# A change to a kernel

A Trainium2 kernel in raw Bass. Each change is traced through the code before it is run; then its result is given, and at the end why.

## The inputs

From the reference program:

~~~python
D_MODEL = 1024
BATCH = 1
SEQ = 1024
DEPTH = 1
DEC_BATCH = 8
DEC_SEQ = 1
PAST_LEN = 1024
PAGE_SIZE = 128
HEAD_DIM = 64
A_HEADS = 8
A_KV_HEADS = 4
A_GROUP = A_HEADS // A_KV_HEADS
D_ATTN = A_HEADS * HEAD_DIM
IDX_HEADS = 8
IDX_DIM = 64
TOPK_MAX = 256
Q_BLOCK = 128
N_BUCKETS = 32
MAX_DISTANCE = 128
H_HEADS = 8
H_KEY = 64
H_VAL = 64
D_HKEY = H_HEADS * H_KEY
D_HGRN = H_HEADS * H_VAL
HG_CHUNK = 64
D_MIX = D_ATTN + D_HGRN
EPS = 1e-6
SPLIT_WIDTHS = (D_ATTN, A_KV_HEADS * HEAD_DIM, A_KV_HEADS * HEAD_DIM, D_ATTN,
                IDX_HEADS * IDX_DIM, IDX_HEADS, IDX_DIM,
                D_HKEY, D_HKEY, D_HGRN, D_HGRN)
D_IN = sum(SPLIT_WIDTHS)
kernel_name = 'hymba_dsa_hgrn2_step'
F32 = jnp.float32
_drawn_inputs = setup_inputs
def setup_inputs(seed: int = 0) -> dict:
    key = jax.random.key(seed)
    ks = jax.random.split(key, 16)
    n_pages = PAST_LEN // PAGE_SIZE
    n_pool = (DEC_BATCH * n_pages * 5) // 4
    nrm = jax.random.normal
    page_table = jax.random.permutation(ks[0], n_pool)[:DEC_BATCH * n_pages]
    page_table = page_table.reshape(DEC_BATCH, n_pages).astype(jnp.int32)
    return {
        'x_prompt': nrm(ks[1], (BATCH, SEQ, D_MODEL), F32),
        'x_sample': nrm(ks[2], (DEC_BATCH, DEC_SEQ, D_MODEL), F32),
        'cache_k': nrm(ks[3], (DEPTH, n_pool, PAGE_SIZE, A_KV_HEADS, HEAD_DIM), F32),
        'cache_v': nrm(ks[4], (DEPTH, n_pool, PAGE_SIZE, A_KV_HEADS, HEAD_DIM), F32),
        'cache_ik': nrm(ks[5], (DEPTH, n_pool, PAGE_SIZE, IDX_DIM), F32),
        'state_hgrn': 0.5 * nrm(ks[6], (DEPTH, DEC_BATCH, H_HEADS, H_KEY, H_VAL), F32),
        'page_table': page_table,
        'rel_bias': 0.5 * nrm(ks[7], (N_BUCKETS, A_HEADS), F32),
        'ln_g': 1.0 + 0.1 * nrm(ks[8], (DEPTH, D_MODEL), F32),
        'w_in': nrm(ks[9], (DEPTH, D_MODEL, D_IN), F32) * D_MODEL ** -0.5,
        'q_norm_g': 1.0 + 0.1 * nrm(ks[10], (DEPTH, HEAD_DIM), F32),
        'k_norm_g': 1.0 + 0.1 * nrm(ks[11], (DEPTH, HEAD_DIM), F32),
        'hgrn_lb': nrm(ks[12], (DEPTH + 1, D_HKEY), F32),
        'hgrn_norm_g': 1.0 + 0.1 * nrm(ks[13], (DEPTH, H_VAL), F32),
        'w_out': nrm(ks[14], (DEPTH, D_MIX, D_MODEL), F32) * D_MIX ** -0.5,
    }
def setup_inputs(seed=0):
    import zlib
    import numpy as np
    out = dict(_drawn_inputs(seed))
    spreads = {}
    factors = {'rel_bias': 3.125, 'q_norm_g': 8.0}
    for name, (base, spread) in spreads.items():
        noise = np.random.default_rng([zlib.crc32(name.encode()), seed]).standard_normal(out[name].shape)
        drawn = base * np.exp(spread * noise) if base else spread * noise
        out[name] = __import__('jax').numpy.asarray(drawn.astype(out[name].dtype))
    for name, factor in factors.items():
        out[name] = (out[name] * factor).astype(out[name].dtype)
    return out
~~~

## The kernel

This version passes the check below. Parts that the changes do not touch are left out, as marked.

~~~python
import numpy as np
import concourse.bass as bass
from concourse import mybir
from contextlib import ExitStack
F32 = mybir.dt.float32
F32R = mybir.dt.float32r
BF16 = mybir.dt.bfloat16
F16 = mybir.dt.float16
I32 = mybir.dt.int32
ACT = mybir.ActivationFunctionType
ALU = mybir.AluOpType
AX = mybir.AxisListType
# ... lines 13 to 15 left out
T = 1024
NT = T // P
SB = 8
TT = T + SB
PAST = 1024
NPG = PAST // P
NPOOL = 80
HD = 64
AH, KVH, IH, HH = 8, 4, 8, 8
NG = HH // 2
SUB = 32
NSUB = P // SUB
TOPK = 256
EPS = 1e-6
NEG = -1e30
# ... lines 31 to 35 left out
ROUNDS = 31
BR = SB * AH
def rows(i):
# ... lines 39 to 63 stand in the diff
IX_JOBS = 5
def jobs(u):
    kind = UNITS[u][0] if u < NU else "out"
    if u == 0:
        return [(x, "T", b, c) for x, b, c in FRONT]
    if u == 1 or u == NU - 1:
        return []
    if u == NU - 2:
# ... lines 72 to 80 left out
JOB0 = [0]
for _u in range(NU + NUO):
    JOB0.append(JOB0[-1] + len(jobs(_u)))
LOWS = JOB0[3]
# ... lines 85 to 87 left out
KEYS_ROWS_AT, SAMPLE_AT, SAMPLE_SUM_AT = 5, 21, 22
def lows_for(t, h):
    chunk = t // 3
# ... lines 91 to 102 stand in the diff
OPREV = [max([m for m in range(y) if OBANK[m] == OBANK[y]], default=-1) for y in range(len(OUTS))]
OEND = [max(y for y, o in enumerate(OUTS) if o[0] == v) + 1 for v in range(NUO)]
STAGED = ("v", "gh", "ga", "q", "k")
HGU = [UNITS.index(("hg", j)) for j in range(NG)]
STG_UNITS = [u for u in range(NU) if UNITS[u][0] in STAGED]
CHUNK0 = [JOB0[u + 2] + 4 for u in HGU]
EVENTS = {}
for _lag, _kind in ((2, "out"), (0, "intra"), (1, "keys")):
    for _j in range(NG):
        for _c in range(NT):
            EVENTS.setdefault(CHUNK0[_j] + _c + _lag, []).append((_kind, _j, _c))
SC0 = {t: sum(P * (x + 1) for x in range(2, t)) for t in range(2, NT)}
SCW = sum(P * (x + 1) for x in range(2, NT))
def hymba_step(nc, x_prompt, x_sample, w_main, w_ix, cache_kt, cache_v, cache_ikt, state, pages,
# ... lines 117 to 119 left out
    with ExitStack() as ctx:
# ... lines 121 to 149 left out
        STAT = sb("x_stats", [4, NT + 1])
# ... lines 151 to 162 left out
        CNT = sb("count", [7])
        NEED = sb("need", [7])
        U = sb("bits_so_far", [7], I32)
        XM = sb("sign_flip", [7], I32)
        CAND = sb("candidate", [7], I32)
        HIT = sb("bit_kept", [7], I32)
        SQK = sb("qk_square_sums", [3, NT + 1, 12])
        SHO = sb("ho_square_sums", [3, NT, 8])
        DE = sb("chunk_decay", [2, NT])
# ... lines 172 to 183 left out
        RS = sb("row_sum", [2, 8])
# ... lines 185 to 192 left out
        QS, KA, KB, _ = over(XR0, ("qT_stack", [AH, TT], F32R), ("kT_high", [KVH, TT], F32R),
# ... lines 194 to 196 left out
        QRS, KRS, _ = over(W0 - 4096, ("q_rows_sample", [512], F32), ("k_rows_sample", [KVH, 2, HD], F32))
# ... lines 198 to 203 left out
        OSM, _ = over(W0 + 16384, ("out_by_head", [SB, UW], F32))
        assert _e <= cur[0]
        S0 = cur[0]
        SC = sb("scores", [SCW])
        SCS = sb("scores_sample", [PAST + 32])
# ... lines 209 to 216 left out
        QR, KR, _ = over(S0 + SCW * 2, ("q_rows", [2, 512], F32), ("k_rows", [2, KVH, 2, HD], F32))
        SQ, _ = over(S0 + SCW * 2, ("square", [512], F32))
        XRS, YST, _ = over(S0 + SCW * 4, ("x_res", [2, UW], F32), ("y_rows", [2, UW], F32))
        MSKS, PTP, _e = over(S0 + SCW * 4, ("mask_sample", [PAST + 16], BF16), ("prob_T", [NPG, BR], F32))
        assert _e <= R0_, (_e, R0_)
        FB, QB, _ = over(R0_, ("decay_log", [T], F32), ("hq", [T], F32))
        PSM, _ = over(cur[0], ("prob_sample", [PAST + 4], F32))
        JK0 = cur[0]
        JK = sb("flag", [PAST + 8], F16)
        CU = sb("flag_count", [PAST + 8], F16)
        IKT2, _ = over(R0_, ("index_keys_T2", [PAST], F32))
        JA, _ = over(JK0, ("square_junk", [D], BF16))
        AGR, _ = over(JK0, ("agate_in", [2, 512], F32))
# ... lines 230 to 236 left out
        HV, HK, QI, ATB, HO, _e = over(I0, ("hv", [NT + 1, 512], F32), ("hk", [T], F32), ("q_decayed", [T], F32),
                               ("intra", [2, 2, P], F32), ("ho_rows", [NT, P], F32))
        QD, _ = over(_e - NT * P * 4, ("q_decayed_ref", [T], F32))
        assert _e <= cur[0], (_e, cur[0])
        AO, PB, _e = over(I0, ("attn_out", [NT + 1, 512], F32), ("prob", [3, T], F32))
        QPD, JKS, CUS, _ = over(I0, ("q_padded", [2, SB, BR], F32), ("flag_sample", [PAST + 8], F16),
                                ("flag_count_sample", [PAST + 8], F16))
        assert _e <= cur[0]
        TRF, ANT, _ = over(cur[0], ("causal_add_f", [P], F32), ("antidiagonal", [P], F32))
# ... lines 246 to 249 left out
        KT = sb("k_ref", [NT * SUB * 10])
# ... lines 251 to 260 left out
        IQP, _ = over(ST_OFF + 2048, ("iq_padded", [4, BR], F32))
# ... lines 262 to 292 left out
        OH, REL, _ = over(ST_OFF, ("bucket_of_distance", [UL], F32), ("rel_bias", [AH], F32))
        def row0(i):
            return min(i, NT) * P
# ... lines 296 to 301 stand in the diff
        for n in range(2 * SB):
# ... lines 303 to 311 stand in the diff
            SIDE.setdefault(VALUES_AT[b], []).append(("values", b))
        for m, v in HIGH_AT.items():
            SIDE.setdefault(m, []).append(("weights", v))
        for x, m in enumerate(MIX_AT):
            SIDE.setdefault(m - 2, []).append(("mix_rows", x))
            SIDE.setdefault(m, []).append(("mix", x))
        for y, m in enumerate(OUT_AT):
            SIDE.setdefault(m, []).append(("out", y))
            SIDE.setdefault(m + 1, []).append(("residual", y))
# ... lines 321 to 325 left out
        def inverse_root(eng, link, out, x, tmp, done=None):
# ... lines 327 to 336 left out
        def load_weights(sp, u):
            w = width(u)
            for h in range(2):
                n = 2 * u + h
                ge(sp, s["weights_low_ready"], n - 1)
                src = w_ix[h] if u == UIX else w_main[u if u < UIX else u - 1, h]
                sp.dma_start(WR[:, h, :, 0:w], src).then_inc(s[f"weights_in{h}"], 16)
        def split_w(gp, u):
            w = width(u)
            for h in range(2):
                gp.wait_ge(s["weights_high_ready"], 2 * u + h + 1)
                gp.tensor_tensor(WL[:, u % 2, 4 * h:4 * h + 4, 0:w], WR[:, h, :, 0:w],
                                 f(WH[:, u % 2, 4 * h:4 * h + 4, 0:w]), ALU.subtract)\
                    .then_inc(s["weights_low_ready"], 1)
        def load_rows(sp, i):
            sl = i % 2
            if i < 2:
                for x in range(4):
                    sp.wait_ge(s[f"rows_out{x}"], QOUT[x])
                sp.wait_ge(s["masks_ready"], 6)
# ... lines 357 to 363 left out
        def load_sample_rows(sp):
            sp.wait_ge(s["weights_low_ready"], 2 * NU)
# ... lines 366 to 372 left out
        def load_key_pages(sp, n):
            b, first, x = n % SB, n // SB * 4, key_buffer(n)
            if n == 0:
                sp.wait_ge(s["weights_low_ready"], 2 * NU)
            elif n < 3:
                sp.wait_ge(s["job_done"], JOB0[NU])
            elif n == 3:
                sp.wait_ge(s["sample_q_transposed"], 1)
                sp.wait_ge(s["new_key_products_ready"], 1)
# ... lines 382 to 389 left out
        def sp_last_unit(sp, q):
# ... lines 391 to 401 left out
            if q == 8:
                sp.wait_ge(s["bias_table_out"], 16)
                sp.wait_ge(s["prep_done"], NG)
                sp.dma_start(BRAW[:, :, :], bass.AP(d_ut, 0, [[1, P], [UL, AH], [1, NEAR]])).then_inc(s["bias_in"], 16)
            if q == 15:
                sp.wait_ge(s["chunk_output_copied"], NT * NG)
                sp.dma_start(d_ho[0:T, (NG - 1) * P:NG * P].rearrange("(c s) n -> s c n", s=P), HO[:, :, :])\
                    .then_inc(s["ho_out"], 16)
                sp.wait_ge(s["state_updated"], NT * NG)
                for hh in range(2):
# ... lines 412 to 417 stand in the diff
            def load_value_pages(b):
                x = b % 4
                if b < 2:
                    sp.wait_ge(s["sample_hgrn_ready"], 1)
                    sp.wait_ge(s["sample_state_out"], 32)
                elif b < 4:
                    sp.wait_ge(s["sample_keys_done"], 16)
                else:
                    sp.wait_ge(s["sample_values_done"], b - 3)
                pages_ = [sp.value_load(PT_[0:1, b * NPG + g:b * NPG + g + 1], min_val=0, max_val=NPOOL - 1)
                          for g in range(NPG)]
                for g, page in enumerate(pages_):
                    sp.dma_start(VP[x][:, g, :], cache_v[bass.ds(page, 1)].rearrange("a k n -> (a k) n"))\
                        .then_inc(s[f"value_pages_in{x}"], 16)
            def load_mix(x):
                i = ORDER[x]
                ge(sp, s["mix_transposed"], 2 * (x - 1))
                ge(sp, s["mix_attn_ready"], x - 1)
                for dst, src in ((HOR, d_ho), (HGR, d_gh), (AGR, d_ga)):
                    sp.dma_start(dst[0:rows(i), x % 2, :], src[row0(i):row0(i) + rows(i), :])\
                        .then_inc(s[f"mix_in{x % 2}"], 16)
# ... lines 439 to 447 left out
            def store_y(y):
                sp.wait_ge(s["y_ready"], y + 1)
                sp.dma_start(y_part(y, y_prompt, y_sample), YST[0:rows(ORDER[OUTS[y][1]]), y % 2, :])\
                    .then_inc(s[f"y_out{y % 2}"], 16)
                if y + 2 < len(OUTS):
                    load_res(y + 2)
            store_keys(sp, NT - 1)
            for n in range(1, 2 * SB):
                load_key_pages(sp, n)
                if n == 4:
                    sp.dma_start(S0T[:, :, :, :], state.rearrange("a k b j v -> (a k) b j v")).then_inc(s["states_in"], 16)
                    sp.wait_ge(s["hv_out"], 32)
                    for hh in range(2):
                        sp.dma_start(VBT[hh * HD:(hh + 1) * HD, :, :, :].rearrange("p b j v -> p (b j) v"),
                                     bass.AP(d_hv, hh * HD, [[0, HD], [P, SB * NG], [1, HD]])).then_inc(s["states_in"], 16)
                if n == 14:
                    sp.wait_ge(s["sample_state_ready"], 1)
                    for hh in range(2):
# ... lines 466 to 491 stand in the diff
            sp.wait_ge(s["sample_out_copied"], SB)
            for kv in range(KVH):
                sp.dma_start(d_ao.rearrange("b (k g d) -> k g b d", g=2, d=HD)[kv],
                             OSM[2 * kv:2 * kv + 2, :, kv * HD:(kv + 1) * HD]).then_inc(s["sample_attn_out"], 16)
            load_mix(2)
            sp.wait_ge(s["sample_attn_out"], 16 * KVH)
            sp.dma_start(AO[0:SB, NT, :], d_ao).then_inc(s["sample_attn_in"], 16)
            load_mix(3)
            load_weights(sp, NU + 1)
# ... lines 501 to 518 stand in the diff
            sp.wait_ge(s["k_out0"], 16 * 4)
            sp.wait_ge(s["k_out1"], 16 * 4)
            sp.wait_ge(s["early_outputs_stored"], 48)
            sp.wait_ge(s["y_out0"], len(OUTS) * 8)
            sp.wait_ge(s["y_out1"], len(OUTS) * 8)
            sp.wait_ge(s["sample_state_out"], 32)
            sp.wait_ge(s["final_state_out"], 32)
        def gp_tail(gp, link):
            def roots(t):
                x, out, tmp = (t[:, k, :, :].rearrange("p i h -> p (i h)") for k in (0, 1, 2))
                link(gp.tensor_scalar(x, x, 1.0 / HD, EPS, ALU.mult, ALU.add))
                inverse_root(gp, link, out, x, tmp)
            def sample_state():
# ... lines 532 to 536 left out
                gp.tensor_tensor(S0T[:, :, :, :], S0T[:, :, :, :], VBT[:, :, :, :], ALU.add).then_inc(s["sample_state_ready"], 1)
# ... lines 538 to 545 left out
            def gain(x):
                r = rows(ORDER[x])
                gp.wait_ge(s[f"mix_in{x % 2}"], 48 * (x // 2 + 1))
                hg = HGR[0:r, x % 2, :].rearrange("p (h d) -> p h d", d=HD)
                gp.tensor_tensor(hg, hg, rep(HNG[0:r, :], HH), ALU.mult).then_inc(s["gate_ready"], 1)
# ... lines 551 to 558 left out
            gp.wait_ge(s["chunk_output_ready"], NT * NG)
            gp.memset(QPD[:, :, :, :], 0.0).then_inc(s["sample_q_cleared"], 1)
            sample_state()
            gp.wait_ge(s["chunk_output_copied"], NT * NG)
# ... lines 563 to 566 left out
            gp.tensor_scalar(HOSM[0:BR, :], HOSM[0:BR, :], MN[0:BR, 1:2], 0.0, ALU.mult, ALU.add).then_inc(s["sample_hgrn_normed"], 1)
# ... lines 568 to 585 left out
        def act_bias(act):
            act.wait_ge(s["bias_in"], 16)
            act.wait_ge(s["intra_products_ready"], NT * NG)
# ... lines 589 to 596 left out
        def act_tail(act, link, high_w):
            def sample(kind, b):
# ... lines 599 to 613 left out
                elif kind == "values":
                    act.wait_ge(s["sample_values_done"], b + 1)
                    act.activation(OSM[0:SB, b, :], ps(6, UW, SB, o=b % 2 * UW), ACT.Copy).then_inc(s["sample_out_copied"], 1)
                elif kind == "mask" and b == 2:
                    act.wait_ge(s["sample_max_ready"], 1)
                    act.activation(PSM[0:BR, 0:PAST + 1], PSM[0:BR, 0:PAST + 1], ACT.Exp, scale=HD ** -0.5,
                                   bias=SMS[0:BR, 1:2], accum_out=SMS[0:BR, 2:3]).then_inc(s["sample_exp_ready"], 1)
# ... lines 621 to 626 left out
            act.wait_ge(s["ho_out"], 16 * NG)
            for m in range(NA + 1):
                if m < NA:
# ... lines 630 to 633 left out
                    act.activation(PB[:, m % 3, 0:w], ps(2 * (m % 2), w), ACT.Exp, scale=HD ** -0.5, bias=NB[:, h:h + 1],
                                   accum_out=RS[:, t % 2, h:h + 1]).then_inc(s["probs_ready"], 1)
# ... lines 636 to 649 left out
        def dve_mask(dve, link, k, r, sc, w, flag, total, out):
            thr = CAND[0:r, k:k + 1].bitcast(F32)
            link(dve.tensor_scalar(flag[0:r, 0:w], sc, thr, None, ALU.is_equal))
            link(dve.tensor_tensor_scan(total[0:r, 0:w], flag[0:r, 0:w], flag[0:r, 0:w], 0.0, ALU.add, ALU.max))
            link(dve.scalar_tensor_tensor(total[0:r, 0:w], total[0:r, 0:w], NEED[0:r, k:k + 1], flag[0:r, 0:w],
                                          ALU.is_le, ALU.mult))
            link(dve.scalar_tensor_tensor(flag[0:r, 0:w], sc, thr, total[0:r, 0:w], ALU.is_gt, ALU.add))
            dve.tensor_scalar(out, flag[0:r, 0:w], -1.0, -NEG, ALU.add, ALU.mult).then_inc(s["masks_ready"], 1)
# ... lines 658 to 676 left out
        def sample_round(dve, link, b, flag):
            if b == 0:
                link(dve.tensor_scalar(flag, SCS[0:SB, 0:PAST + 1], 0.0, None, ALU.is_ge, ALU.add, accum_out=CNT[0:SB, 6:7]))
                link(dve.tensor_scalar(XM[0:SB, 6:7], CNT[0:SB, 6:7], float(TOPK), -1.0, ALU.is_lt, ALU.mult))
            link(dve.scalar_tensor_tensor(CAND[0:SB, 6:7], U[0:SB, 6:7], BITI[0:SB, b:b + 1], XM[0:SB, 6:7],
                                          ALU.bitwise_or, ALU.bitwise_xor))
            link(dve.tensor_scalar(flag, SCS[0:SB, 0:PAST + 1], CAND[0:SB, 6:7].bitcast(F32), None,
                                   ALU.is_ge, ALU.add, accum_out=CNT[0:SB, 6:7]))
            link(dve.tensor_scalar(HIT[0:SB, 6:7], CNT[0:SB, 6:7], float(TOPK), BITF[0:SB, b:b + 1],
                                   ALU.is_ge, ALU.mult))
            link(dve.tensor_tensor(U[0:SB, 6:7], U[0:SB, 6:7], HIT[0:SB, 6:7], ALU.bitwise_or))
# ... lines 688 to 697 left out
        def dve_builds(dve, link, chain):
            dve.wait_ge(s["job_copied"], JOB0[UNITS.index(("q", 1)) + 1])
            x, out, tmp = (SQK[:, k, :, :].rearrange("p i h -> p (i h)") for k in (0, 1, 2))
            link(dve.tensor_scalar(x, x, 1.0 / HD, EPS, ALU.mult, ALU.add))
            link(dve.tensor_scalar(out.bitcast(I32), x.bitcast(I32), -0.5, 1597463007.0, ALU.mult, ALU.add))
            for n in range(3):
                link(dve.tensor_tensor(tmp, out, out, ALU.mult))
                link(dve.scalar_tensor_tensor(tmp, tmp, -0.5, x, ALU.mult, ALU.mult))
# ... lines 706 to 712 stand in the diff
                if i + 2 < NT:
                    dve_norm(dve, link, chain, i + 2)
# ... lines 715 to 719 left out
        def dve_tail(dve, link):
# ... lines 721 to 744 left out
            def sample(kind, b):
                if kind == "queries":
# ... lines 747 to 751 left out
                    dve.reduce_sum(SN[0:SB, :], SQ[0:SB, :].rearrange("p (h d) -> p h d", d=HD), axis=AX.X)\
                        .then_inc(s["new_key_products_ready"], 1)
                elif kind == "new_key":
                    dve.wait_ge(s["new_key_spread"], 1)
# ... lines 756 to 769 stand in the diff
                    else:
                        dve.wait_ge(s["sample_logits_ready"], 1)
                    dve.tensor_copy(PSM[0:BR, b * 512:(b + 1) * 512], ps(6, 512, BR)).then_inc(s["sample_half_copied"], 1)
                elif kind == "mask":
                    dve.wait_ge(s["sample_mask_spread"], b + 1)
                    if b < 2:
                        dve.wait_ge(s["sample_half_copied"], 2)
                        c = slice(b * 512, (b + 1) * 512)
                        dve.tensor_tensor(PSM[0:BR, c], PSM[0:BR, c], ps(6, 512, BR), ALU.add).then_inc(s["sample_half_masked"], 1)
# ... lines 779 to 835 left out
        def pe_build(pe, i):
            pe.wait_ge(s["qk_normed"], i + 1)
            if i == 0:
                pe.wait_ge(s["job_copied"], JOB0[LAST])
# ... lines 840 to 847 left out
        def pe_tail(pe):
            def scores(m):
                t, h = tile(m), m % AH
                w = P * (t + 1)
                if m == 0:
                    pe.wait_ge(s["job_copied"], JOB0[NU])
                    pe.wait_ge(s["bias_low_ready"], 1)
                    pe.wait_ge(s["masks_ready"], 6)
# ... lines 856 to 877 left out
            def transposes(m):
# ... lines 879 to 881 left out
                else:
                    pe.wait_ge(s["chunk_output_copied"], NT * NG)
                    pe.wait_ge(s["state_part_decayed"], NT * NG)
# ... lines 885 to 887 left out
            def values(m):
                t, h = tile(m), m % AH
                evacuated(m)
                if m == 0:
                    pe.wait_ge(s["values_in"], 16)
                    pe.wait_ge(s["intra_copied"], NT * NG)
# ... lines 894 to 928 left out
            def sample(kind, b):
# ... lines 930 to 984 left out
                elif kind == "values":
# ... lines 986 to 993 left out
                    pe.matmul(dst, PN[0:SB, AH * b:AH * (b + 1)], VN[0:SB, :], start=False, stop=True)\
                        .then_inc(s["sample_values_done"], 1)
# ... lines 996 to 1017 left out
        def _(sp):
# ... lines 1019 to 1047 left out
            for u in range(3, NU):
# ... lines 1049 to 1052 left out
                for q, (v, form, i, c) in enumerate(jobs(u)):
# ... lines 1054 to 1062 left out
                    if kind in STAGED:
# ... lines 1064 to 1070 left out
                        sp.dma_start(dst, STG[0:rows(i), staged % 4, :]).then_inc(s[f"rows_out{staged % 4}"], 16)
# ... lines 1072 to 1076 left out
                if u - 3 in HGU[:NG - 1]:
                    j = HGU.index(u - 3)
                    ge(sp, s["chunk_output_copied"], NT * (j + 1))
                    sp.dma_start(d_ho[0:T, j * P:(j + 1) * P].rearrange("(c s) n -> s c n", s=P), HO[:, :, :])\
                        .then_inc(s["ho_out"], 16)
            sp_tail(sp)
        @block.gpsimd
        def _(gp):
            chain = [0]
            def link(ins):
                chain[0] += 1
                ins.then_inc(s["gp_chain"], 1)
                gp.wait_ge(s["gp_chain"], chain[0])
# ... lines 1090 to 1093 left out
            def prep(j):
# ... lines 1095 to 1097 left out
                b4 = FB[:, :].rearrange("p (n t) -> p n t", t=SUB)
                ref = b4[:, :, SUB // 2 - 1]
                ge(gp, s["ho_out"], 16 * j)
                gp.tensor_tensor(QD[:, :].rearrange("p (n t) -> p n t", t=SUB), b4, bc(ref, SUB), ALU.subtract)
                b8 = FB[:, :].rearrange("p (c t) -> p c t", t=P)
                o = 0
                for i in range(NSUB):
                    w = SUB * (i + 1)
                    gp.tensor_tensor(KT[:, o:o + NT * w].rearrange("p (c t) -> p c t", t=w),
                                     bc(ref[:, i:NT * NSUB:NSUB], w), b8[:, :, 0:w], ALU.subtract)
# ... lines 1108 to 1116 stand in the diff
                    w = SUB * (i + 1)
                    kt = KT[:, o:o + NT * w].rearrange("p (c t) -> p c t", t=w)
# ... lines 1119 to 1121 left out
            def chunk(kind, j, c):
# ... lines 1123 to 1126 left out
                elif kind == "keys":
                    gp.wait_ge(s["state_part_decayed"], n + 1)
                    gp.tensor_tensor(TMP[:, n % 2, :], TMP[:, n % 2, :], BM[:, :], ALU.mult).then_inc(s["state_part_masked"], 1)
                else:
# ... lines 1131 to 1133 left out
                    gp.tensor_tensor(ST[:, j, :], ST[:, j, :], TMP[:, n % 2, :], ALU.add).then_inc(s["state_updated"], 1)
# ... lines 1135 to 1146 left out
            split_w(gp, 0)
            split_w(gp, 1)
            gp.wait_ge(s["page_rows_in"], 32)
            link(gp.tensor_scalar(PGX[:, :], PGX[:, :], float(HD), 0.0, ALU.mult, ALU.add))
            link(gp.tensor_tensor(PGX[:, :], PGX[:, :], ROWN[:, :], ALU.add))
            for bp in range(3):
                load_index_keys(bp)
# ... lines 1154 to 1160 stand in the diff
                        gp.wait_ge(s["index_scores_added"], 24 + 4 * (t - 1))
                        diag = SC[:, SC0[t] + P * t:SC0[t] + P * (t + 1)]
                        gp.affine_select(out=diag, in_=diag, compare_op=ALU.is_ge, fill=UNSEEN, base=0,
                                         pattern=[[-1, P]], channel_multiplier=1).then_inc(s["index_scores_causal"], 1)
                    load_index_keys(3)
                if u == 4:
                    gp.wait_ge(s["sample_index_ready"], 1)
# ... lines 1168 to 1181 left out
        def _(act):
            chain = [0]
            def link(ins):
                chain[0] += 1
                ins.then_inc(s["act_chain"], 1)
                act.wait_ge(s["act_chain"], chain[0])
            def squares(i):
# ... lines 1189 to 1191 left out
                act.activation(JA[0:r, :], x_buf(i)[0:r], ACT.Square,
                               accum_out=STAT[0:r, 0, i:i + 1]).then_inc(s["x_squares_ready"], 1)
# ... lines 1194 to 1199 left out
            def high_w(u):
# ... lines 1201 to 1203 left out
                elif NU > u > 2:
                    act.wait_ge(s["job_done"], JOB0[u - 1])
                elif u == NU:
                    act.wait_ge(s["sample_values_done"], SB)
                elif u == NU + 1:
                    act.wait_ge(s["sample_values_done"], SB)
                    act.wait_ge(s["sample_attn_out"], 16 * KVH)
                elif u > NU + 1:
                    act.wait_ge(s["out_done"], OEND[u - NU - 2])
# ... lines 1213 to 1216 left out
            def prep_log(j):
                act.wait_ge(s["job_copied"], JOB0[HGU[j] + 1])
                if j == 0:
                    act.wait_ge(s["lb_terms_ready"], 2)
                c = slice(j, j + 1)
                act.activation(KSS[:, j, :], FS[:, j, :], ACT.Identity, scale=NOML[:, c], bias=OML[:, c])
# ... lines 1223 to 1234 stand in the diff
                    last = act.activation(QT[r, hh, :], QD[r, :], ACT.Copy)
                last.then_inc(s["q_by_head_ready"], 1)
            def chunk(kind, j, c):
# ... lines 1238 to 1251 left out
                else:
# ... lines 1253 to 1257 left out
                    for hh in range(2):
                        act.activation(ps(4, HD, o=P + hh * HD), ps(4, HD, o=hh * HD), ACT.Square, scale=HD ** -0.5,
                                       accum_out=SHO[:, 0, c, 2 * j + hh:2 * j + hh + 1])
                    act.activation(HO[:, c, :], ps(4, P), ACT.Copy, scale=HD ** -0.5).then_inc(s["chunk_output_copied"], 1)
            staged = [0]
            def evac(unit, q):
# ... lines 1264 to 1304 left out
                elif kind in STAGED:
# ... lines 1306 to 1309 left out
                    if kind in ("q", "k"):
                        h0 = AH if kind == "k" else a * 4
                        for h in range(4):
                            last = act.activation(ps(bank, HD, r, o=UW + h * HD), ps(bank, HD, r, o=h * HD), ACT.Square,
                                                  accum_out=SQK[0:r, 0, i, h0 + h:h0 + h + 1])
# ... lines 1315 to 1344 left out
            act.activation(RI[:, 0:1], CNT[:, 0:1], ACT.Square)
# ... lines 1346 to 1353 left out
            for i in range(6, NT + 1):
                squares(i)
# ... lines 1356 to 1361 stand in the diff
                    if n < 4:
                        high_x(1 + n // 2, range(4 * (n % 2), 4 * (n % 2) + 4))
# ... lines 1364 to 1367 left out
                    if n == JOB0[2]:
# ... lines 1369 to 1371 left out
                    if n == SAMPLE_SUM_AT:
                        act.wait_ge(s["early_outputs_stored"], 32)
                        act.wait_ge(s["sample_index_done"], 4)
# ... lines 1375 to 1380 stand in the diff
                        act_bias(act)
                    if n in BUILD_AT:
# ... lines 1383 to 1390 stand in the diff
            chain = [0]
            def link(ins):
                chain[0] += 1
                ins.then_inc(s["dve_chain"], 1)
                dve.wait_ge(s["dve_chain"], chain[0])
            dve.memset(STAT[:, 0, :], 1.0)
            dve.memset(SQK[:, 0, :, :], 1.0)
            dve.memset(CNT[:, :], 0.0)
            dve.memset(U[:, :], 0).then_inc(s["init_dve"], 1)
# ... lines 1400 to 1421 left out
            def constants():
# ... lines 1423 to 1426 left out
                dve.tensor_scalar(OML[:, :], LB[:, :], -1.0, 1.0, ALU.mult, ALU.add).then_inc(s["lb_terms_ready"], 1)
                dve.tensor_scalar(NOML[:, :], LB[:, :], 1.0, -1.0, ALU.mult, ALU.add).then_inc(s["lb_terms_ready"], 1)
# ... lines 1429 to 1444 left out
            def add_scores(m):
                t, h = ITEMS[m]
                w = P * (t + 1)
                sc = SC[:, SC0[t]:SC0[t] + w]
                dve.wait_ge(s["index_relu_ready"], m + 1)
                if h == 0:
                    ins = dve.tensor_scalar(sc, RB[:, m % 2, 0:w], IW[:, t, h:h + 1], None, ALU.mult)
                else:
                    dve.wait_ge(s["index_scores_added"], m)
                    ins = dve.scalar_tensor_tensor(sc, RB[:, m % 2, 0:w], IW[:, t, h:h + 1], sc, ALU.mult, ALU.add)
                ins.then_inc(s["index_scores_added"], 1)
            def index_weights():
                dve.wait_ge(s["index_weights_spread"], 1)
                dve.wait_ge(s["const_in"], CONSTS_IN)
                link(dve.tensor_tensor(HMT[0:BR, :], ps(7, IH, BR), HM[0:BR, 0:8], ALU.mult))
# ... lines 1460 to 1465 stand in the diff
            def search():
                dve.wait_ge(s["index_scores_causal"], 6)
                count(lambda k: 0.0, ALU.is_ge, chain[0])
                chain[0] += 6
                link(dve.tensor_scalar(XM[:, 0:6], CNT[:, 0:6], float(TOPK), -1.0, ALU.is_lt, ALU.mult))
            tiles = [(t - 2, SC[:, SC0[t]:SC0[t] + P * (t + 1)], P * (t + 1)) for t in range(2, NT)]
            def count(threshold, op, done):
                for k, sc, w in tiles:
                    dve.tensor_scalar(JK[:, 0:w], sc, threshold(k), None, op, ALU.add,
                                      accum_out=CNT[:, k:k + 1]).then_inc(s["dve_chain"], 1)
                    dve.wait_ge(s["dve_chain"], done + k + 1)
            def rounds(a, b):
                start = chain[0]
                with dve.Fori(a, b) as it:
                    done = (it - a) * 9 + start
                    dve.scalar_tensor_tensor(CAND[:, 0:6], U[:, 0:6], BITI[:, bass.ds(it, 1)], XM[:, 0:6],
                                             ALU.bitwise_or, ALU.bitwise_xor).then_inc(s["dve_chain"], 1)
                    dve.wait_ge(s["dve_chain"], done + 1)
                    count(lambda k: CAND[:, k:k + 1].bitcast(F32), ALU.is_ge, done + 1)
                    dve.tensor_scalar(HIT[:, 0:6], CNT[:, 0:6], float(TOPK), BITF[:, bass.ds(it, 1)],
                                      ALU.is_ge, ALU.mult).then_inc(s["dve_chain"], 1)
                    dve.wait_ge(s["dve_chain"], done + 8)
                    dve.tensor_tensor(U[:, 0:6], U[:, 0:6], HIT[:, 0:6], ALU.bitwise_or).then_inc(s["dve_chain"], 1)
                    dve.wait_ge(s["dve_chain"], done + 9)
                chain[0] = start + 9 * (b - a)
# ... lines 1491 to 1494 left out
            def masks():
# ... lines 1496 to 1499 left out
                for k, sc, w in tiles:
                    dve_mask(dve, link, k, P, sc, w, JK, CU, MSK[:, SC0[k + 2]:SC0[k + 2] + w])
                    dve.wait_ge(s["masks_ready"], k + 1)
# ... lines 1503 to 1510 left out
            for u in (0, 2, 3):
                for q, (v, form, i, c) in enumerate(jobs(u)):
                    n = JOB0[u] + q
# ... lines 1514 to 1517 left out
                    if n == JOB0[2]:
                        constants()
                    for m in ITEMS_AT.get(n, ()):
                        if m == 0:
# ... lines 1522 to 1536 stand in the diff
        @block.tensor
        def _(pe):
# ... lines 1539 to 1547 left out
            def chunk(kind, j, c):
# ... lines 1549 to 1551 left out
                if kind == "intra":
# ... lines 1553 to 1563 left out
                    pe.transpose(ps(bank, P, o=256), KT[:, o + c * P:o + (c + 1) * P], IDN[:, :]).then_inc(s["intra_products_ready"], 1)
# ... lines 1565 to 1673 left out
def _columns():
    q, k, v, ga, iq, ix, hq, hf, hi, gh = 0, 512, 768, 1024, 1536, 2048, 2120, 2632, 3144, 3656
    part = {"iq": iq, "hv": hi, "q": q, "k": k, "v": v, "gh": gh, "ga": ga}
    out = []
    for kind, a in UNITS:
# ... lines 1679 to 1714 left out
def kernel(**inputs):
# ... lines 1716 to 1742 left out
    for name, a in data.items():
        a = np.ascontiguousarray(a)
        arrays[f"in_{name}"] = a
        args.append(nc.dram_tensor(f"in_{name}", a.shape, mybir.dt.from_np(a.dtype), kind="ExternalInput").ap())
    for i, shape in enumerate(_OUTS):
        args.append(nc.dram_tensor(f"out_{i}", shape, F32, kind="ExternalOutput").ap())
# ... lines 1749 to 1751 left out
~~~

## The check

Each version is built for the chip and then run in the instruction-level simulator with its race detector on. The run must end, and the outputs must be finite and agree with the reference within bounds. A version can fail by a data race, a semaphore race, a deadlock, NaN or inf, wrong values, a read of memory that it has not written, or a refusal by the build. The simulator fills memory that was never written with NaN and refuses most reads of bytes that still belong to an earlier tile. The race detector takes semaphore waits and drains, with what follows from them, as order. Queue order serves between TensorE's matmuls and transposes, except in the row-tile case below; on another engine it does not order a compute instruction's write after an earlier compute instruction's read, whatever the distance. It also counts as data races, when nothing orders them, two engines on one PSUM bank and 32-partition quadrant, reads included; two matmuls from different row tiles of one tiling mode into one bank and quadrant; and two Pool instructions in which different Q7 cores both read or both write the same 16 partitions, the cores being counted from each operand's start partition. A wait on an engine's compute instruction covers its earlier compute instructions. Most reads of SBUF or PSUM bytes last written under another tensor's name are refused, padding included.

## Change 1, to the kernel above

~~~diff
--- before.py
+++ after.py
@@ -39,25 +39,23 @@
     return P if i < NT else SB
 CHUNKS = [(0, 384), (384, 384), (768, 264)]
 UNITS = [("ix", 0), ("iq", 0), ("iq", 1), ("gh", 0), ("hg", 0), ("hv", 0), ("hv", 1),
-         ("hg", 1), ("k", 0), ("q", 0), ("hg", 2), ("q", 1), ("v", 0),
-         ("hg", 3), ("gh", 1), ("ga", 0), ("ga", 1)]
+         ("hg", 1), ("k", 0), ("q", 0), ("hg", 2), ("q", 1), ("gh", 1),
+         ("hg", 3), ("v", 0), ("ga", 0), ("ga", 1)]
 NU = len(UNITS)
 LATE = 6
 NUO = D // UW
 UIX = UNITS.index(("ix", 0))
 XW = IH + HD
 KEYS_AT = [-1] + [1 + int(0.8 * n) for n in range(1, 2 * SB)]
-EARLY = 6
-ROUNDS_AT = [int(r / 1.5) for r in range(ROUNDS - EARLY)]
 HGRN_AT = KEYS_AT[-1] + 1
-MASK_AT = [ROUNDS_AT[-1] + 1 + c for c in range(3)]
+MASK_AT = [HGRN_AT + 1 + c for c in range(3)]
 SOFT_AT = MASK_AT[-1]
-VALUES_AT = [SOFT_AT + 6 + b for b in range(4)] + [SOFT_AT + 11 + 2 * b for b in range(4)]
+VALUES_AT = [SOFT_AT + x for x in (6, 7, 8, 9, 11, 12, 14, 15)]
 SHARED_FROM = SOFT_AT
 ORDER = [7, 6, 5, 4, 3, NT, 2, 1, 0]
-MIX_AT = [38, 40, 42, 43, 45, 47, 53, 60]
-OUT_AT = [43, 45, 46, 48, 50, 52, 55, 57, 59, 61, 63]
-HIGH_AT = {38: 0, 47: 1}
+MIX_AT = [34, 36, 38, 40, 44, 46, 52, 60]
+OUT_AT = [41, 43, 45, 47, 48, 50, 51, 53, 55, 56, 58, 60, 62]
+HIGH_AT = {34: 0, 44: 1}
 def width(u):
     return XW if u == UIX else UW
 FRONT = [(0, 0, 0), (1, 0, 0), (1, 1, 0), (0, 0, 1), (0, 0, 2), (1, 0, 1), (1, 1, 1), (1, 0, 2), (1, 1, 2)]
@@ -91,12 +89,12 @@
     return max(IX_JOBS, (3, 7, 9)[chunk] if h < 4 else JOB0[2] + 2 * chunk + 2)
 LAST = NU - 2
 BIAS_AT = JOB0[LAST] + 13
-ROWS_AT = JOB0[LAST - 1] + 7
+ROWS_AT = JOB0[LAST - 1] + 1
 BUILD_AT = {JOB0[LAST] + q: i for q, i in ((4, 0), (6, 1), (8, 2), (10, 3), (12, 4), (14, 5), (16, 6), (17, 7))}
 BANK = [n % 4 if n < JOB0[LAST] else (n - JOB0[LAST]) % 2 for n in range(JOB0[NU])]
 PREV = [max([m for m in range(n) if BANK[m] == BANK[n]], default=-1) for n in range(JOB0[NU])]
-OUTS = [(0, x) for x in range(7)] + [(1, 0), (1, 1), (1, 2), (0, 7), (1, 3), (1, 4), (1, 5), (0, 8)]
-OUTS += [(1, x) for x in range(6, NT + 1)]
+OUTS = [(0, x) for x in range(6)] + [(1, 0), (1, 1), (0, 6), (1, 2), (1, 3), (1, 4), (0, 7)]
+OUTS += [(1, 5), (1, 6), (1, 7), (0, 8), (1, 8)]
 OUTS += [(v, x) for v in (2, 3) for x in range(NT + 1)]
 IN_LOOP = len(OUT_AT)
 OBANK = [(1, 3)[y % 2] if y < IN_LOOP else (0, 2, 1, 3)[(y - IN_LOOP) % 4] for y in range(len(OUTS))]
@@ -296,6 +294,8 @@
         ALLS = [sum(1 for g in range((NT + 1) * len(STG_UNITS)) if g % 4 == x) * 16 for x in range(4)]
         QOUT = [sum(1 for g in range((NT + 1) * (STG_UNITS.index(UNITS.index(("q", 1))) + 1)) if g % 4 == x) * 16
                 for x in range(4)]
+        VOUT = [sum(1 for g in range((NT + 1) * (STG_UNITS.index(UNITS.index(("v", 0))) + 1)) if g % 4 == x) * 16
+                for x in range(4)]
         NA = NT * AH
         SIDE = {-1: [("queries", 0)], 0: [("new_key", 0)], HGRN_AT: [("hgrn", 0)],
                 SOFT_AT + 4: [("probs_T", 0)], SOFT_AT + 5: [("prob_new", 0)]}
@@ -303,9 +303,8 @@
             SIDE.setdefault(KEYS_AT[n], []).append(("keys", n))
             if n % SB == SB - 1:
                 SIDE[KEYS_AT[n]].append(("logits", n // SB))
-        for r, m in enumerate(ROUNDS_AT):
-            SIDE.setdefault(m, []).append(("round", EARLY + r))
-        SIDE[ROUNDS_AT[-1]].append(("sample_mask", 0))
+        for m in range(5):
+            SIDE.setdefault(1 + m, []).append(("sample_mask", m))
         for c, m in enumerate(MASK_AT):
             SIDE.setdefault(m, []).append(("mask", c))
         for b in range(SB):
@@ -412,6 +411,8 @@
                     sp.dma_start(s_prompt[0, 0].rearrange("(j a) k v -> a k j v", a=2)[hh],
                                  ST[hh * HD:(hh + 1) * HD, :, hh * HD:(hh + 1) * HD]).then_inc(s["final_state_out"], 16)
                 sp.wait_ge(s["chunk_output_ready"], NT * NG)
+                for x in range(4):
+                    sp.wait_ge(s[f"rows_out{x}"], VOUT[x])
                 sp.dma_start(VT[:, :, :], v_prompt[0, 0].rearrange("(t p) h d -> p t (h d)", p=P)).then_inc(s["values_in"], 16)
                 sp.dma_start(VN[0:SB, :], v_sample[:, :, 0].rearrange("a b h d -> (a b) (h d)")).then_inc(s["new_values_in"], 16)
         def sp_tail(sp):
@@ -466,26 +467,22 @@
                         sp.dma_start(s_sample[0].rearrange("b (j a) k v -> a k (b j) v", a=2)[hh],
                                      S0T[hh * HD:(hh + 1) * HD, :, :, :].rearrange("p b j v -> p (b j) v"))\
                             .then_inc(s["sample_state_out"], 16)
+            for x in range(4):
+                sp.wait_ge(s[f"rows_out{x}"], ALLS[x])
+            sp.wait_ge(s["ho_out"], 16 * NG)
+            sp.wait_ge(s["k_out0"], 16 * 4)
+            sp.wait_ge(s["k_out1"], 16 * 4)
             for b in range(4):
                 load_value_pages(b)
             sp.wait_ge(s["sample_hgrn_normed"], 1)
             sp.dma_start(d_ho[T:TT, :].rearrange("b (h v) -> (b h) v", v=HD), HOSM[0:BR, :]).then_inc(s["ho_out"], 16)
-            sp.wait_ge(s["masks_ready"], 6)
-            sp.wait_ge(s["ho_out"], 16 * NG)
-            for x in range(4):
-                sp.wait_ge(s[f"rows_out{x}"], ALLS[x])
             sp.wait_ge(s["sample_probs_transposed"], 1)
             sp.wait_ge(s["new_prob_diag_ready"], 1)
-            load_value_pages(4)
-            sp.wait_ge(s["new_key_products_ready"], 1)
-            sp.wait_ge(s["k_out0"], 16 * 4)
-            sp.wait_ge(s["k_out1"], 16 * 4)
             load_mix(0)
-            load_value_pages(5)
             load_mix(1)
-            load_value_pages(6)
-            load_value_pages(7)
-            sp.wait_ge(s["sample_values_done"], SB)
+            for b in range(4, SB):
+                load_value_pages(b)
+            sp.wait_ge(s["sample_values_done"], SB - 1)
             load_weights(sp, NU)
             load_res(0)
             load_res(1)
@@ -501,18 +498,19 @@
             load_mix(4)
             sp.wait_ge(s["ho_out"], 16 * (NG + 1))
             load_mix(5)
-            load_mix(6)
             store_y(0)
             store_y(1)
+            load_mix(6)
+            store_y(2)
             load_mix(7)
-            store_y(2)
             store_y(3)
-            load_mix(8)
             store_y(4)
+            load_weights(sp, NU + 2)
             store_y(5)
             store_y(6)
-            load_weights(sp, NU + 2)
-            for y in range(7, len(OUTS)):
+            store_y(7)
+            load_mix(8)
+            for y in range(8, len(OUTS)):
                 if y == OEND[1]:
                     load_weights(sp, NU + 3)
                 store_y(y)
@@ -706,7 +704,7 @@
                 link(dve.scalar_tensor_tensor(out, tmp, 1.5, out, ALU.add, ALU.mult))
             dve_norm(dve, link, chain, 0)
             dve_norm(dve, link, chain, 1)
-            for b in range(EARLY):
+            for b in range(23, ROUNDS):
                 sample_round(dve, link, b, JK[0:SB, 0:PAST + 1])
             for i in range(NT):
                 dve_build(dve, i)
@@ -756,14 +754,22 @@
                     link(dve.tensor_tensor(HMT[0:BR, :], ps(7, AH, BR), HM[0:BR, 0:8], ALU.mult))
                     link(dve.reduce_sum(IWC[0:BR, :], HMT[0:BR, :], axis=AX.X))
                     dve.tensor_tensor(SMS[0:BR, 3:4], IWC[0:BR, :], ps(7, 1, BR, o=8), ALU.add).then_inc(s["new_key_score_ready"], 1)
-                elif kind == "round":
-                    sample_round(dve, link, b, JKS[0:SB, 0:PAST + 1])
                 elif kind == "sample_mask":
-                    link(dve.tensor_tensor(CAND[0:SB, 6:7], U[0:SB, 6:7], XM[0:SB, 6:7], ALU.bitwise_xor))
-                    link(dve.tensor_scalar(JKS[0:SB, 0:PAST + 1], SCS[0:SB, 0:PAST + 1], CAND[0:SB, 6:7].bitcast(F32), None,
-                                           ALU.is_gt, ALU.add, accum_out=CNT[0:SB, 6:7]))
-                    link(dve.tensor_scalar(NEED[0:SB, 6:7], CNT[0:SB, 6:7], -1.0, float(TOPK), ALU.mult, ALU.add))
-                    dve_mask(dve, link, 6, SB, SCS[0:SB, 0:PAST + 1], PAST + 1, JKS, CUS, MSKS[0:SB, 0:PAST + 1])
+                    flag, total = JKS[0:SB, 0:PAST + 1], CUS[0:SB, 0:PAST + 1]
+                    sc, thr = SCS[0:SB, 0:PAST + 1], CAND[0:SB, 6:7].bitcast(F32)
+                    if b == 0:
+                        link(dve.tensor_tensor(CAND[0:SB, 6:7], U[0:SB, 6:7], XM[0:SB, 6:7], ALU.bitwise_xor))
+                        link(dve.tensor_scalar(flag, sc, thr, None, ALU.is_gt, ALU.add, accum_out=CNT[0:SB, 6:7]))
+                        link(dve.tensor_scalar(NEED[0:SB, 6:7], CNT[0:SB, 6:7], -1.0, float(TOPK), ALU.mult, ALU.add))
+                    elif b == 1:
+                        link(dve.tensor_scalar(flag, sc, thr, None, ALU.is_equal))
+                    elif b == 2:
+                        link(dve.tensor_tensor_scan(total, flag, flag, 0.0, ALU.add, ALU.max))
+                    elif b == 3:
+                        link(dve.scalar_tensor_tensor(total, total, NEED[0:SB, 6:7], flag, ALU.is_le, ALU.mult))
+                    else:
+                        link(dve.scalar_tensor_tensor(flag, sc, thr, total, ALU.is_gt, ALU.add))
+                        dve.tensor_scalar(MSKS[0:SB, 0:PAST + 1], flag, -1.0, -NEG, ALU.add, ALU.mult).then_inc(s["masks_ready"], 1)
                 elif kind == "logits":
                     if b == 0:
                         dve.wait_ge(s["sample_keys_done"], SB)
@@ -1108,9 +1114,13 @@
                     o += NT * w
                 gp.tensor_tensor(DE[:, 1, :], b8[:, :, P - 1], ref[:, NSUB - 1:NT * NSUB:NSUB], ALU.subtract)
                 gp.tensor_scalar(DE[:, 0, :], b8[:, :, P - 1], 1.0, 0.0, ALU.mult, ALU.add).then_inc(s["exponents_ready"], 1)
-                gp.wait_ge(s["exponentials_ready"], j + 1)
+                gp.wait_ge(s["exponentials_ready"], 3 * j + 1)
                 gp.tensor_tensor(QD[:, :], QD[:, :], QB[:, :], ALU.mult).then_inc(s["q_decayed_ready"], 1)
+                gp.wait_ge(s["exponentials_ready"], 3 * j + 2)
                 gp.tensor_tensor(QI[:, :], QI[:, :], QB[:, :], ALU.mult)
+                if HGU[j] + 3 < NU:
+                    split_w(gp, HGU[j] + 3)
+                gp.wait_ge(s["exponentials_ready"], 3 * j + 3)
                 k8 = HK[:, :].rearrange("p (c t) -> p c t", t=P)
                 o = 0
                 for i in range(NSUB):
@@ -1154,7 +1164,7 @@
             split_w(gp, 2)
             gp.wait_ge(s["const_in"], CONSTS_IN)
             for u in range(2, NU):
-                if u + 1 < NU:
+                if u + 1 < NU and u - 2 not in HGU:
                     split_w(gp, u + 1)
                 if u == 3:
                     for t in range(2, NT):
@@ -1223,12 +1233,17 @@
                 act.activation(FS[:, j, :], FS[:, j, :], ACT.Identity, scale=OML[:, c], bias=LB[:, c])
                 act.activation(HK[:, :], FB[:, :], ACT.Identity, scale=NOML[:, c], bias=OML[:, c])
                 act.activation(FB[:, :], FB[:, :], ACT.Ln, scale=OML[:, c], bias=LB[:, c]).then_inc(s["decay_logs_ready"], 1)
-            def prep_exp(j):
-                act.wait_ge(s["exponents_ready"], j + 1)
-                act.activation(QD[:, :], QD[:, :], ACT.Exp)
-                act.activation(QI[:, :], FB[:, :], ACT.Exp)
-                act.activation(KT[:, :], KT[:, :], ACT.Exp)
-                act.activation(DE[:, :, :], DE[:, :, :], ACT.Exp).then_inc(s["exponentials_ready"], 1)
+            def prep_exp(j, part):
+                if part == 0:
+                    act.wait_ge(s["exponents_ready"], j + 1)
+                    last = act.activation(QD[:, :], QD[:, :], ACT.Exp)
+                elif part == 1:
+                    last = act.activation(QI[:, :], FB[:, :], ACT.Exp)
+                else:
+                    act.activation(KT[:, :], KT[:, :], ACT.Exp)
+                    last = act.activation(DE[:, :, :], DE[:, :, :], ACT.Exp)
+                last.then_inc(s["exponentials_ready"], 1)
+            def prep_heads(j):
                 act.wait_ge(s["q_decayed_ready"], j + 1)
                 for hh in range(2):
                     r = slice(hh * HD, hh * HD + HD)
@@ -1356,6 +1371,8 @@
             for u in (0, *range(2, NU)):
                 if 1 < u < NU - 1:
                     high_w(u + 1)
+                if u - 2 in HGU:
+                    prep_exp(HGU.index(u - 2), 2)
                 for q in range(len(jobs(u))):
                     n = JOB0[u] + q
                     evac(u, q)
@@ -1375,6 +1392,10 @@
                         act.activation(RSM[0:BR, :], ps(4, PAST + 1, BR), ACT.Relu).then_inc(s["sample_index_relu"], 1)
                     if u - 1 in HGU and q == 1:
                         prep_log(HGU.index(u - 1))
+                    if u - 1 in HGU and q in (6, 7):
+                        prep_exp(HGU.index(u - 1), q - 6)
+                    if u - 2 in HGU and q == 1:
+                        prep_heads(HGU.index(u - 2))
                     for event in EVENTS.get(n, ()):
                         chunk(*event)
                     if n == BIAS_AT:
@@ -1383,8 +1404,6 @@
                         if n == JOB0[NU] - 1:
                             act.activation(RI[:, 0:1], IDN[:, 0:1], ACT.Exp)
                         act_query_tile(act, BUILD_AT[n])
-                if u - 1 in HGU:
-                    prep_exp(HGU.index(u - 1))
             act_tail(act, link, high_w)
         @block.vector
         def _(dve):
@@ -1460,6 +1479,9 @@
                 link(dve.reduce_sum(IWC[0:BR, :], HMT[0:BR, :], axis=AX.X))
                 dve.tensor_scalar(WSEL[0:BR, :], HM[0:BR, 8:16], IWC[0:BR, 0:1], None, ALU.mult)\
                     .then_inc(s["index_weights_selected"], 1)
+            def sample_rounds(a, b):
+                for n in range(a, b):
+                    sample_round(dve, link, n, JK[0:SB, 0:PAST + 1])
             def sample_scores():
                 dve.wait_ge(s["sample_index_summed"], 1)
                 dve.tensor_copy(SCS[0:SB, 0:PAST + 1], ps(4, PAST + 1, SB)).then_inc(s["sample_index_ready"], 1)
@@ -1522,15 +1544,19 @@
                             index_weights()
                         add_scores(m)
             search()
-            rounds(0, 3)
+            rounds(0, 7)
             sample_scores()
+            dve.wait_ge(s["sample_index_ready"], 1)
+            sample_rounds(0, 2)
             scan(0)
-            rounds(3, 15)
+            rounds(7, 19)
             scan(1)
-            rounds(15, 26)
+            rounds(19, 30)
+            sample_rounds(2, 4)
             scan(2)
-            rounds(26, ROUNDS)
+            rounds(30, ROUNDS)
             masks()
+            sample_rounds(4, 23)
             scan(3)
             dve_builds(dve, link, chain)
             dve_tail(dve, link)
~~~

### Trace

1. Hunks in order.
   - UNITS: `("gh", 1)` goes to 12 and `("v", 0)` to 14. MASK_AT, VALUES_AT, MIX_AT, OUT_AT and HIGH_AT are re-timed.
   - ROWS_AT moves from +7 to +1; OUTS is reordered.
   - VOUT is new, on `rows_out0..3`.
   - SIDE drops the rounds and spreads `sample_mask` over m=1..5.
   - The VT/VN loads gain VOUT waits.
   - The SP tail moves waits and loads; `sample_values_done` SB becomes SB-1.
   - DVE sample rounds move into the search. The mask is split in five (JKS, CUS, MSKS, CAND, NEED).
   - `exponentials_ready` counts 3 per j; `split_w` moves inside `prep`; `prep_exp` is cut in parts and `prep_heads` is added.

2. Units. HGU = [4,7,10,13], NU = 17. `_columns` iterates UNITS, so columns follow the order. The staged units are gh0, k, q0, q1, gh1, v, ga0, ga1. QOUT covers 36 rows, VOUT 54 (v is rows 45..53), giving 14,14,13,13 increments of 16.

3. Can VOUT be met by a later row? SP waits while ga rows also increment `rows_out`. Row g+4 reuses slot `staged % 4` of STG, so its evacuation must follow row g's store; that ACT wait is left out. QOUT has the same form, with later rows in flight. Both v_prompt and v_sample reads then follow the full count, which the Trainium skill's DMA page requires of a DMA reading another's output. By q==15 of unit 15 every v store has been issued by SP, so no self-block.

4. `split_w`. Skipped at u = 6, 9, 12, 15 (units 7, 10, 13, 16); `prep(j)` does HGU[j]+3 = 7, 10, 13, 16. Each is split once, between its neighbours, whether `prep` is called at HGU+1 or HGU+2 (the call is left out). For j=0: gp needs `weights_high_ready` 15 and 16, produced by ACT's `high_w(7)` at the start of u=6, behind `job_done` JOB0[6]. PE reaches that with unit 5 weights only. SP's load for unit 7 needs counts 13 and 14, from `split_w(6)` at gp u=5. ACT issues `high_w(7)` before `prep_exp(0, 2)` and neither waits for the KT products, so no cycle. For j=3, `high_w(16)` at u=15 needs JOB0[15]; same shape.

5. Exponentials. ACT at u=5: part 0 after q=6 (count 1), part 1 after q=7 (2); u=6 start: part 2 (3). gp waits 3j+1 before QD, 3j+2 before QI, 3j+3 before KT. Last, j=3: 10, 11, 12. Unit 14 is an ordinary unit with rows 0..8, so q 6 and 7 should exist, though the job list is left out. `prep_heads` at q=1 waits `q_decayed_ready` j+1, raised before the split, so ACT is not held by gp's later wait. Chunk events begin at JOB0[HGU+2]+4, later than q=1.

6. Overwrites by moved parts. Part 1 writes QI at unit HGU[j+1]+1, q=7; chunk j's outputs end ten jobs after CHUNK0, in unit HGU[j+1], and ACT has waited for them. QD shares bytes with HO: gp waits `ho_out` 16*j before QD, and HO writes follow PE work that needs `q_by_head_ready`. Both close. Any unseen wait on `exponentials_ready` cannot be judged.

7. Search. Sample rounds 0-1, 2-3, 4-22, 23-30 cover 31 bits once, b==0 first. Vector rounds 0-6, 7-18, 19-29, 30 cover 31. `chain[0] = start + 9 * (b - a)` keeps the count right across `link` calls. Sample state is column 6; rounds use 0:6. U column 6 is set by `dve.memset(U[:, :], 0)`. SCS is copied by DVE, and `dve.wait_ge(s["sample_index_ready"], 1)` orders the read; the VectorE page says that its DRAIN does not make a same-engine read-after-write safe. JK after `masks()` is ordered by `dve.wait_ge(s["masks_ready"], k + 1)`. What gp does after that semaphore at u==4 is left out.

8. Does the earlier ROWS_AT block? SP at unit 14 waits `masks_ready` 6; DVE reaches the masks after scan(2), which needs unit 10 and the first two jobs of unit 11. ACT may stall on staging slots, but scan(3) and masks need nothing of unit 14's later stores before the masks. No cycle. QR/KR take 8192 bytes at S0+8448, ending before SCS at S0+16896.

9. Split mask. m=1..5 runs the same operations, each linked but the last, which increments `masks_ready`; CAND 6 and NEED 6 have no other tail writer in the printed lines. MSKS shares SCS bytes, but is written after the linked `is_gt`, SCS's last read. JKS was written from m=0 before and now from m=1, so later than HV's readers. MASK_AT = 15,16,17, after logits at 6 and 13.

10. Removed SP waits. `masks_ready` 6 remains in `load_rows`; `new_key_products_ready` in `load_key_pages` n==3; ALLS, `ho_out`, `k_out` move up. `load_mix(0)` and `(1)` lose implied `sample_values_done` 1 and 2. AGR lies on JK, whose last use is in `dve_builds`, before `sample_probs_transposed`. HOR and HGR addresses are left out.

11. SB-1: may `load_weights(NU)` hit page buffer 3 while b=7 reads it? QRS/KRS at W0-4096 and key buffer 0 both wait only for `weights_low_ready` 2*NU, which suggests WR is W0-8192..W0. A value buffer is 8192 bytes. Seven done frees buffer 2; `high_w(NU)` still waits SB. Safe if buffer 2 is the one on WR; that line is left out. XRS covers 2048 bytes of MSKS (2080), not PTP, so b=7's probabilities survive.

12. Output pacing. Tile index x finishes near m=8x+8: mixes 4, 6, 7 at 44, 52, 60 follow 40, 48, 56. Outs use mixes 4..7 at 48, 50, 55, 62, after 44, 46, 52, 60. SP: `load_mix(6)` needs mix 4 (44), and residual 4 at 49 needs `store_y(2)` (46). `load_weights(NU+2)` needs unit 18 split (high at 44) before residual 7 at 54. `load_mix(8)` needs mix 6 (52) before residual 10 at 59. All precede. Scores from m=32 are at most 512 wide, leaving banks 1 and 3 for outs from 41. OEND[0]=17, OEND[1]=18 follow OUTS.

13. Weighing: no printed line yields a cycle, a stale read or an unordered overwrite. The riskiest new access is the WR load after seven value products, closed only by the inferred layout plus ACT's wait for SB. Next is `load_mix` ahead of the value waits. The forecast is a pass.

Verdict before the run: it passes the check (chance of passing: 73 in 100).

### Result

The version passed the check. It also gave the right result on a Trainium2 chip.

## Why change 1 passed

A near version failed with a data race:

~~~text
RaceCondition: Single-core race (core 0)
WRITE(prob_sample_135) without proper synchronization with prior op WRITE(agate_in_140) that updates mix_in1 to 48, but this WRITE only waited on mix_in1 >= 0. The prior op is SDMA packets on HWDGE queue of SP (qSPDynamicHW) engines 0,1,2,3,4,5,6,7,8,9,10,11,12,13,14,15 (#249 on engine 0).
Prior Instruction I-1451 :  SP DMACopy out=[dt.float32@agate_in_140_set+512:[[1024, 128], [1, 512]]] in=[dt.float32@agate_spill_set+393216:[[512, 128], [1, 512]]] queue=qSPDynamicHW mode=Copy oob_is_err=True cce_op=AluOpType.bypass single_packet=False ant_dge_precooked=True  update:S[mix_in1]+=16
[cut]
~~~

From that version to this one:

~~~diff
--- before.py
+++ after.py
@@ -473,16 +473,16 @@
             sp.wait_ge(s["k_out0"], 16 * 4)
             sp.wait_ge(s["k_out1"], 16 * 4)
-            load_mix(0)
-            load_mix(1)
             for b in range(4):
                 load_value_pages(b)
             sp.wait_ge(s["sample_hgrn_normed"], 1)
             sp.dma_start(d_ho[T:TT, :].rearrange("b (h v) -> (b h) v", v=HD), HOSM[0:BR, :]).then_inc(s["ho_out"], 16)
+            sp.wait_ge(s["sample_probs_transposed"], 1)
+            sp.wait_ge(s["new_prob_diag_ready"], 1)
+            load_mix(0)
+            load_mix(1)
             for b in range(4, SB):
                 load_value_pages(b)
             sp.wait_ge(s["sample_values_done"], SB - 1)
             load_weights(sp, NU)
-            sp.wait_ge(s["sample_probs_transposed"], 1)
-            sp.wait_ge(s["new_prob_diag_ready"], 1)
             load_res(0)
             load_res(1)
~~~

The riskiest place is the mix load moved ahead of the last value pages. `PSM, _ = over(cur[0], ...)` is directly followed by `JK0 = cur[0]`, and AGR is laid over JK0. AGR's 2 × 512 × 4 = 4096 bytes therefore lie on PSM, the sample probabilities (1028 × 4 = 4112 bytes). PSM is written in the attention tail, among others (logits at m = 6 and 13, masks and Exp at m = 15 to 17) by the DVE logits copies and mask adds and by the ACT Exp.

`sp.wait_ge(s["sample_probs_transposed"], 1)` keeps this right. It stands before `load_mix(0)` both in the earlier passing kernel and here, so the AGR DMA is issued only after PSM's probabilities have been transposed.

The near version called `load_mix(0)` and `load_mix(1)` before the value loads, with that wait only after `load_weights(sp, NU)`. Its message names the DMA into `agate_in_140_set+512`. Source offset 393216 = 768 × 512 is row 768, tile 6 = `ORDER[1]`, so this is `load_mix(1)`. A PSM write met it with `mix_in1 >= 0`. Which PSM write is cut off; likely a copy, mask add or Exp.

The deciding rule comes from the code's overlay and the message. It agrees with the skill's statement that the engines synchronize only through semaphores.

The trace in hindsight. The forecast was right. Step 10 decided it: it saw the moved `load_mix` and named `sample_probs_transposed`. It gave JK as what AGR lies on and omitted PSM, the later user of those bytes, so the real hazard was closed only in part.

False: step 6, "end ten jobs after CHUNK0"; the last output event is at CHUNK0 + 7 + 2, nine after, and the conclusion stands.

Step 11 rested on an inferred WR layout, step 8 on the left-out `scan`, and step 3 on a left-out staging wait. The pass settles these for the simulator; the correct chip result is separate evidence.

To carry over. When a DMA load moves earlier on its queue, list every buffer overlaid on its destination, the latest user included, and check that a wait for that user's last read still stands before the load.
